# Two transformer layers with mixed attention, memory cross-attention and mixture of experts

A Trainium2 kernel in Tile, and a series of changes to it. Each change is traced through the code, then its result is given.

The kernel takes 256 tokens of width 1024 through a mixer, a cross-attention, a mixture of experts and a second attention layer, with the residual stream `h` kept in SBUF. `gemm` multiplies high and low float32r halves of activations and weights into PSUM tiles of tag `mm`, while transposes and small products use tag `sm`, each with 4 slots. In the expert part, eight groups of four experts consume 24 weight units each, and `ORDER` decides from which ring (`w1`, `w2`, `w3` or `ut`) each unit takes its slot. A loop over `n_over` handles experts with more than 32 tokens. Data dependencies and slot releases are tracked automatically, and `tc.issue_after` only shapes the order on one engine's queue.

## The kernel

This version passes the check below. Parts that the changes do not touch are left out, as marked.

~~~python
from contextlib import ExitStack, nullcontext
import numpy as np
import concourse.bass as bass
import concourse.tile as tile
from concourse import mybir
from concourse._compat import with_exitstack
F32 = mybir.dt.float32
F32R = mybir.dt.float32r
BF = mybir.dt.bfloat16
I32 = mybir.dt.int32
U8 = mybir.dt.uint8
OP = mybir.AluOpType
AF = mybir.ActivationFunctionType
AX = mybir.AxisListType
P = 128
T = 256
D = 1024
PSUM = bass.MemoryType.PSUM
NEG = -1e30
LAM_INIT = 0.8 - 0.6
PRIO = 400
V_MIX, V_CROSS, V_MEM, V_FFN, V_IN2, V_MEM2, V_MERGE = 0, 8, 16, 24, 32, 40, 48
V_DAQ, V_DAK, V_DAO, V_GLAO, V_CQ, V_CK = 72, 73, 74, 75, 76, 78
NVEC = 80
C_ID, C_U, C_IOTA, C_ROW, C_ONE, C_COS, C_SIN, C_CAUS = 0, 128, 256, 320, 321, 449, 577, 705
NCST = 961
M_TRI, M_BLK, M_MSK, M_PAIR = 0, 384, 640, 896
NMX = 898
def shape_constants():
# ... lines 30 to 33 left out
    L = (same & (i[:, None] <= i[None, :])).astype(np.float32)
# ... lines 35 to 58 left out
def tile_layers(ctx: ExitStack, tc: tile.TileContext, A, out, dbg=None, upto=99):
    nc = tc.nc
    V, S, PE, G, SP = nc.vector, nc.scalar, nc.tensor, nc.gpsimd, nc.sync
    R1, R2, R3, UT, K2A, K2B = 5, 6, 1, 8, 26, 31
    REUSE = dict(reuse_waits="tile")
    PAD_SMALL, PAD_MX, PAD_MOE = 96, 224, 96
    const = ctx.enter_context(tc.tile_pool(name="const", bufs=1))
    small = ctx.enter_context(tc.tile_pool(name="small", bufs=4))
    pads = ctx.enter_context(tc.tile_pool(name="pads", bufs=1))
    ring1 = ctx.enter_context(tc.tile_pool(name="ring1", bufs=1))
    utp = ctx.enter_context(tc.tile_pool(name="utp", bufs=1))
    wspf = ctx.enter_context(tc.tile_pool(name="wspf", bufs=1))
    pmm = ctx.enter_context(tc.tile_pool(name="pmm", bufs=4, space=PSUM))
    psm = ctx.enter_context(tc.tile_pool(name="psm", bufs=4, space=PSUM))
    st = {"ring2": None, "n": 0, "wls": [], "floor": 10 ** 9}
    ORDER = "222222uuuu11111uuu3u"
    def unit(dt=F32):
        if st["ring2"] is None:
            return ring1.tile([P, 2048], dt, tag="w1", name="w1", bufs=R1)
        r = ORDER[st["n"] % len(ORDER)]
        st["n"] += 1
        if r == "u":
            return ut((P, 2048), dt)
        if r == "1":
            return ring1.tile([P, 2048], dt, tag="w1", name="w1", bufs=R1)
        if r == "2":
            return st["ring2"].tile([P, 2048], dt, tag="w2", name="w2", bufs=R2)
        return st["ring3"].tile([P, 2048], dt, tag="w3", name="w3", bufs=R3)
    def pad(pool, nbytes):
        G.memset(pool.tile([P, nbytes // 4], F32, name="pad")[:, :1], 0.0)
    def mmp(shape=(P, 512)):
        return pmm.tile(list(shape), F32, tag="mm", name="mm")
    def smp(shape=(P, 512)):
        return psm.tile(list(shape), F32, tag="sm", name="sm")
    def tiny(n, dt=F32):
        return small.tile([P, n], dt, tag=f"t{n}", name=f"t{n}", bufs=8 if n < 32 else 3)
    def k2(shape=(P, 512), dt=F32):
        return st["k2"].tile(list(shape), dt, tag="k2", name="k2")
    def ut(shape=(P, 2048), dt=F32, name="ut"):
        return utp.tile(list(shape), dt, tag="ut", name=name, bufs=UT)
    class InOrder:
        def __init__(self, ps=None):
            self.last = None
            if ps is not None:
                V.memset(ps[(slice(None),) + (0,) * (len(ps.shape) - 2) + (slice(0, 1),)], 0.0)
        def __call__(self, *a, **k):
            with tc.issue_after(self.last.ins) if self.last else nullcontext():
                self.last = PE.matmul(*a, **k)
    def dump(name, ap):
        if dbg is not None and name in dbg:
            SP.dma_start(dbg[name], ap)
    def open_layer(n, k2n, wn):
        st["wsp"] = tc.alloc_tile_pool(name="wsp" + n, bufs=wn, **REUSE)
        st["k2"] = tc.alloc_tile_pool(name="k2" + n, bufs=k2n, **REUSE)
    def close_layer():
        for k in ("k2", "wsp"):
            st[k].release()
# ... lines 116 to 128 left out
    h = const.tile([P, 2, D], F32, name="h")
    cst = const.tile([P, NCST], F32, name="cst")
# ... lines 131 to 133 left out
    vec = const.tile([P, NVEC], F32, name="vec")
    S.dma_start(vec, A["vecT"])
    xT = ut((P, 8, T), name="xT")
    def load_T(t, src):
        return lambda d, n: SP.dma_start(t[:, d:d + n], src[:, d * T:(d + n) * T].rearrange("p (d t) -> p d t", d=n))
    us = w_units(A["w_in"], 0, 512, 0, 8, 2, load_T(xT, A["xT"]))
    mx = tc.alloc_tile_pool(name="mx", bufs=1, **REUSE)
    open_layer("a", K2A, 2)
    cstm = mx.tile([P, NMX + PAD_MX // 4], F32, name="cstm")[:, :NMX]
    wgr = mx.tile([P, 8, 32], F32, name="wgr")
    gw = mx.tile([P, 256], F32, name="gw")
    gb = mx.tile([P, 256], F32, name="gb")
    wrt = mx.tile([P, 320], F32, name="wrt")
    brt = const.tile([P, 40], F32, name="brt")
    lamv = mx.tile([P, 4, 64], F32, name="lamv")
# ... lines 149 to 153 left out
    U = cst[:, C_U:C_U + P]
    hb = const.tile([P, 26], F32, name="hb")
# ... lines 156 to 158 left out
    junk_a = const.tile([P, 512], BF, name="junk_a")
    def col(i):
        return vec[:, i:i + 1]
    def rsqrt(ss, mul, n, eps=1e-6):
# ... lines 163 to 179 left out
    def rsqrt2(x):
# ... lines 181 to 189 left out
        return y
    def row_ms(src):
        p = tiny(4)
        for b in range(2):
            S.activation(junk_a, src(0, b), AF.Square, scale=1 / 32, accum_out=p[:, 2 * b:2 * b + 1])
            V.scalar_tensor_tensor(junk_a, src(1, b), 1 / 1024, src(1, b), op0=OP.mult, op1=OP.mult,
                                   accum_out=p[:, 2 * b + 1:2 * b + 2])
        return p
    def row_stats(p):
        ss, ev = tiny(2), tiny(2)
        V.scalar_tensor_tensor(ss, p[:, 0:2], 1e-6, p[:, 2:4], op0=OP.add, op1=OP.add)
        G.tensor_scalar(ev, ss, 1e-6, None, op0=OP.mult)
        return rsqrt(ss, 1.0, 2, 0.0), ev
    def rows4(t=None):
        if t is not None:
            return lambda tt, b: t[:, tt, b * 512:(b + 1) * 512]
        ts = [[k2() for _ in range(2)] for _ in range(2)]
        return lambda tt, b: ts[tt][b]
    def load_rows(src):
        r = rows4()
        for tt in range(2):
            for b in range(2):
                SP.dma_start(r(tt, b), src[tt * P:(tt + 1) * P, b * 512:(b + 1) * 512])
        return r
# ... lines 214 to 226 left out
    def h_rs():
        ss = tiny(2)
        V.scalar_tensor_tensor(ss, hss["p"][:, 0:2], 1e-6, hss["p"][:, 2:4], op0=OP.add, op1=OP.add)
        return rsqrt2(ss)
    def scaled(xn, src, rs):
        for b in range(2):
            V.tensor_scalar(xn(0, b), src(0, b), rs[:, 0:1], None, op0=OP.mult)
            S.activation(xn(1, b), src(1, b), AF.Copy, scale=rs[:, 1:2])
        return xn
    def evac_split(hi, lo, ps, g=None):
        if g is None:
            S.activation(hi, ps, AF.Copy)
            V.tensor_tensor(lo, ps, hi.bitcast(F32), op=OP.subtract)
        else:
            st["ev"] = (S.activation(hi, ps, AF.Copy, scale=g),
                        V.scalar_tensor_tensor(lo, ps, g, hi.bitcast(F32), op0=OP.mult, op1=OP.subtract))
    def ut_pair():
        return ut((P, 8, T), F32R, "uh"), ut((P, 8, T), F32R, "ul")
    def feature_major(xn, v0, pair=None, qs=range(4)):
        uh, ul = pair or ut_pair()
        for q in qs:
            ps = smp((P, 2, T))
            for tt in range(2):
                for dd in range(2):
                    d = 2 * q + dd
                    PE.transpose(ps[:, dd, tt * P:(tt + 1) * P], xn(tt, d // 4)[:, d % 4 * P:(d % 4 + 1) * P], ident)
            for dd in range(2):
                d = 2 * q + dd
                evac_split(uh[:, d], ul[:, d], ps[:, dd], col(v0 + d))
        return uh, ul
    hsrc = rows4(h)
    def w_split(src, fill):
        d, n = src.shape[1:]
        if fill:
            wh = wspf.tile([P, d * n], F32R, tag="whf", name="whf", bufs=2)
            wl = wspf.tile([P, d * n], F32R, tag="wlf", name="wlf", bufs=2)
        else:
            wh = st["wsp"].tile([P, d * n], F32R, tag="whm", name="whm")
            wl = st["wsp"].tile([P, d * n], F32R, tag="wlm", name="wlm")
# ... lines 266 to 271 left out
        return wh, wl
    def gemm(uT, W, c0, n, form, fill=0, nd=8, ps=None, part=None, us=None, step=None, ends=None, first=None):
        uh, ul = uT
        lo, cnt = part or (0, nd)
        d0, d1 = ends or (0, nd - 1)
        nf = n // P if form == "B" else 0
        if ps is None:
            ps = [mmp((P, 2, T)) for _ in range(nf // 2)] if form == "B" else [mmp() for _ in range(2)]
        at = 0
        if us is None:
            us, at = w_units(W, c0, n, lo, cnt), lo
        step = 1 if fill else step or 2
        for k in range(0, cnt, step):
            if first:
                for dd in range(step):
                    first(lo + k + dd)
            wh, wl = w_split(us[(lo + k - at) // 4][:, (lo + k - at) % 4:(lo + k - at) % 4 + step], fill)
            ds_ = [lo + k + dd for dd in range(step)]
            if form == "A":
                for tt in range(2):
                    for dd, d in enumerate(ds_):
                        o, sl = ps[tt][:, :n], slice(tt * P, (tt + 1) * P)
                        PE.matmul(o, uh[:, d, sl], wh[:, dd], start=d == d0, stop=False)
                        PE.matmul(o, uh[:, d, sl], wl[:, dd], start=False, stop=False)
                        PE.matmul(o, ul[:, d, sl], wh[:, dd], start=False, stop=d == d1)
            else:
                for dd, d in enumerate(ds_):
                    for f in range(nf):
                        o, sl = ps[f // 2][:, f % 2], slice(f * P, (f + 1) * P)
                        PE.matmul(o, wh[:, dd, sl], uh[:, d], start=d == d0 and f % 2 == 0, stop=False,
                                  skip_group_check=True)
                        PE.matmul(o, wh[:, dd, sl], ul[:, d], start=False, stop=False, skip_group_check=True)
                        PE.matmul(o, wl[:, dd, sl], uh[:, d], start=False, stop=d == d1, skip_group_check=True)
        return ps
    class Filler:
        def __init__(self, uT, W, c0, form):
            self.a, self.form, self.ps, self.k = (uT, W, c0), form, None, 0
            self.us = w_units(W, c0, 512, 0, 8)
        def run(self, n=8):
            n = min(n, 8 - self.k)
            self.ps = gemm(*self.a, 512, self.form, fill=1, ps=self.ps, part=(self.k, n), us=self.us)
            self.k += n
    def gemm_res(uT, W, then=None, halves=(0, 1)):
        ps = [None, None]
        for half in halves:
            for blk in range(2):
                ps[blk] = gemm(uT, W, blk * 512, 512, "A", ps=ps[blk], part=(4 * half, 4),
                               ends=(4 * halves[0], 4 * halves[1] + 3))
        for blk in range(2):
            residual(ps[blk], blk)
            if then:
                then(blk)
    W_IN = A["w_in"]
    def split_T(pair, raw, v0):
        return lambda d: evac_split(pair[0][:, d], pair[1][:, d], raw[:, d], col(v0 + d))
# ... lines 327 to 335 left out
    SP.dma_start(cstm, A["cstm"])
    dqps = gemm(u1, W_IN, 0, 512, "B", us=us, step=1, first=split_T(u1, xT, V_MIX))
    ev = st["ev"]
    with tc.issue_after(ev[0].ins), tc.issue_after(ev[1].ins):
        rs1, ev1 = row_stats(row_ms(hsrc))
    msk = mx.tile([P, 256], U8, name="msk")
    G.tensor_copy(msk, cstm[:, M_MSK:M_MSK + 256])
    gps = smp()
    matmul = InOrder()
    for k in range(2):
        for i in range(2):
            for j in range(4):
                matmul(gps[32 * j:32 * j + 32, :T], wgr[:, 4 * k + j], u1[i][:, 4 * k + j].bitcast(F32), start=k + i == 0,
                       stop=k + i == 2, tile_position=(0, 32 * j))
    grT = mx.tile([P, T], F32, name="grT")
    V.tensor_copy(grT, gps[:, :T])
    dqT = [k2((P, 2, T)) for _ in range(2)]
    sqq = [k2((P, 2, T)) for _ in range(2)]
    for f in range(2):
        S.activation(sqq[f], dqps[f], AF.Square)
        V.tensor_scalar(dqT[f], dqps[f], col(V_DAQ), None, op0=OP.mult)
    st["wls"] = []
    dkps = gemm(u1, W_IN, 512, 512, "A")
    wl0 = st["wls"][0]
    zps = smp((P, 2, 256))
    for tt in range(2):
        PE.matmul(zps[:, tt], grT[:, tt * P:(tt + 1) * P], gw, start=True, stop=True)
    z, az = k2((P, 2, 256)), k2((P, 2, 256))
    with tc.issue_after(wl0.ins):
        for tt in range(2):
            V.scalar_tensor_tensor(z[:, tt], zps[:, tt], rs1[:, tt:tt + 1], gb, op0=OP.mult, op1=OP.add)
    V.scalar_tensor_tensor(az, z, -1.0, z, op0=OP.mult, op1=OP.max)
    S.activation(az, az, AF.Exp, scale=-1.0)
    S.activation(az, az, AF.Ln, bias=1.0)
    la = k2((P, 2, 256))
    V.scalar_tensor_tensor(la, z, 0.0, az, op0=OP.min, op1=OP.subtract)
    dump("la", la)
    SP.dma_start(lamv, bass.AP(tensor=A["lam"].tensor, offset=A["lam"].offset, ap=[[0, P], [64, 4], [1, 64]]))
    rq_ps = smp((P, 2, 4, 2))
    for f in range(2):
        for hh in range(2):
            for tt in range(2):
                PE.matmul(rq_ps[:, tt, 2 * f + hh], sqq[f][:, hh, tt * P:(tt + 1) * P],
                          cstm[:, M_PAIR:M_PAIR + 2], start=True, stop=True)
    ssk = tiny(16)
    for tt in range(2):
        sq = k2((P, 8, 64))
        S.activation(sq, dkps[tt].rearrange("p (a b) -> p a b", a=8), AF.Square)
        V.tensor_reduce(ssk[:, 8 * tt:8 * tt + 8], sq, axis=AX.X, op=OP.add)
    rqk = rsqrt([rq_ps.rearrange("p a b c -> p (a b c)"), ssk], 1.0 / 64, 16, ev1)
# ... lines 386 to 388 left out
    V.tensor_scalar(ns_q, rq, -0.125, None, op0=OP.mult)
    Ex = ut((P, 4, 2, T), name="Ex")
    for tt in range(2):
        for f in range(2):
# ... lines 393 to 396 left out
    e_pos, e_run, e_end, e_neg = Ex[:, 0], Ex[:, 1], Ex[:, 2], Ex[:, 3]
    qps = gemm(u1, W_IN, 1536, 512, "B")
    SP.dma_start(cst[:, P:], A["cst"][:, P:])
    kn_ = [k2((P, 8, 64)) for _ in range(2)]
    with tc.issue_after(st["wl"].ins):
# ... lines 402 to 404 left out
    Ub, ones_b = const.tile([P, P], BF, name="Ub"), const.tile([P, P], BF, name="ones_b")
# ... lines 406 to 413 left out
    def mem_T():
        mT.extend(ut_pair())
        for d in range(8):
            split_T(mT, memt, V_MEM)(d)
        mst.extend(row_stats(row_ms(memx)))
# ... lines 419 to 422 left out
    def mem_gemm(i, n=8):
        if i not in mf:
            mf[i] = Filler(mT, A["w_ckv"], i * 512, "A")
        mf[i].run(n)
    def mem_keys(blk):
# ... lines 428 to 436 left out
        for tt in range(2):
            G.tensor_tensor(kn_[tt], kn_[tt], rk[:, 2 * tt:2 * tt + 2, None].to_broadcast([P, 2, 256]), op=OP.mult)
    def mem_keys_T(blk):
        kn_ = mkn[blk]
        for hh in range(2):
            pt = smp((P, 2, T))
            for tt in range(2):
                for cc in range(2):
                    PE.transpose(pt[:, cc, tt * P:(tt + 1) * P], kn_[tt][:, hh, cc * P:(cc + 1) * P],
                                 ident)
            for cc in range(2):
                S.activation(kT[2 * blk + hh][:, cc], pt[:, cc], AF.Copy, scale=col(V_CK + cc))
    def mem_values(blk):
        ps = mf[2 + blk].ps
        if blk == 0:
            vvs.append(ut((P, 4, 512), name="vv"))
        for tt in range(2):
            S.activation(vvs[0][:, 2 * tt + blk], ps[tt], AF.Copy, scale=mst[0][:, tt:tt + 1])
# ... lines 455 to 462 left out
    R1t = mx.tile([P, T], F32, name="R1t")
# ... lines 464 to 469 left out
    lt = mx.tile([P, 64], F32, name="lt")
# ... lines 471 to 475 left out
    nlam = const.tile([P, 1], F32, name="nlam")
# ... lines 477 to 516 left out
    def diff_pT(tt):
        pT = []
        for kt in range(tt + 1):
            ps = smp((P, 4, P))
            for hd in range(4):
                PE.transpose(ps[:, hd], smt[tt][hd][0][:, kt * P:(kt + 1) * P], ident)
            p = k2((P, 4, P))
            S.activation(p, ps, AF.Copy)
            pT.append(p)
        pTd.append(pT)
# ... lines 527 to 648 left out
    ch = cl = None
    def cat(b, src, g, tt):
        ps = smp((P, 4, P))
        for hd in range(4):
            PE.transpose(ps[:, hd], src[:, hd], ident)
        sl = (slice(None), slice(4 * b, 4 * b + 4), slice(tt * P, (tt + 1) * P))
        evac_split(ch[sl], cl[sl], ps, g)
# ... lines 656 to 661 left out
    def uc_half(b):
        uc[:] = feature_major(hsrc, V_CROSS, uc or None, range(2 * b, 2 * b + 2))
    gemm_res((ch, cl), A["w_o"], uc_half, (1, 0))
    dump("h1", h)
    mem_keys_T(0)
    mem_gemm(1)
    evc = row_stats(hss["p"])[1]
# ... lines 669 to 671 left out
    for blk in range(2):
        ps = gemm(uc, A["w_cq"], blk * 512, 512, "B")
        for f in range(2):
            hd = 2 * blk + f
            x = k2((P, 2, T))
            S.activation(x, ps[f], AF.Square)
            for cc in range(2):
                V.tensor_scalar(qT[hd][:, cc], ps[f][:, cc], col(V_CQ + cc), None, op0=OP.mult)
            G.tensor_tensor(x[:, 0], x[:, 0], x[:, 1], op=OP.add)
            sq.append(x[:, 0])
    mem_keys_T(1)
    mem_gemm(2, 4)
    rq_ps = smp((P, 2, 4))
    for hd in range(4):
        for tt in range(2):
            PE.matmul(rq_ps[:, tt, hd:hd + 1], sq[hd][:, tt * P:(tt + 1) * P], ones[:, :1], start=True, stop=True)
    rq = rsqrt(rq_ps.rearrange("p a b -> p (a b)"), 1.0 / 256, 8, evc)
# ... lines 689 to 692 left out
    mem_values(0)
    es = ut((P, 4, 2, T), name="es")
    pt_in = [[None] * 2 for _ in range(4)]
    for hp in range(2):
        for tt in range(2):
            m2, s2, nb, r2 = tiny(2), tiny(2), tiny(2), tiny(2)
            ps = smp((P, 2, T))
            for hh in range(2):
                hd = 2 * hp + hh
                for cc in range(2):
                    PE.matmul(ps[:, hh], qT[hd][:, cc, tt * P:(tt + 1) * P], kT[hd][:, cc], start=cc == 0, stop=cc == 1)
            V.tensor_reduce(m2, ps, axis=AX.X, op=OP.max)
            V.tensor_tensor(nb, m2, ns_q[:, 4 * tt + 2 * hp:4 * tt + 2 * hp + 2], op=OP.mult)
            e = es[:, 2 * hp + tt]
            for hh in range(2):
# ... lines 708 to 717 left out
    for hd in range(4):
# ... lines 719 to 722 left out
        p = wspf.tile([P, 2, T], F32, tag="whf", name="p", bufs=2)
# ... lines 724 to 733 left out
    def by_chunk(t):
        return lambda tt, d: t[:, tt, d * P:(d + 1) * P]
    def rows_T(xfT, x, b):
        for q in range(2 * b, 2 * b + 2):
            ps = smp((P, 2, T))
            for tt in range(2):
                for dd in range(2):
                    d = 2 * q + dd
                    PE.transpose(ps[:, dd, tt * P:(tt + 1) * P], x(tt, d), ident)
            S.activation(xfT[:, 2 * q], ps[:, 0], AF.Copy, scale=col(V_FFN + 2 * q))
            V.tensor_scalar(xfT[:, 2 * q + 1], ps[:, 1], col(V_FFN + 2 * q + 1), None, op0=OP.mult)
    def logits(b):
        rows_T(xfT, by_chunk(h), b)
        if b == 0:
            lps.append(smp((P, 2, 40)))
        for d in range(4 * b, 4 * b + 4):
            for tt in range(2):
                st["busy"] = PE.matmul(lps[0][:, tt], xfT[:, d, tt * P:(tt + 1) * P], wrt[:, d * 40:(d + 1) * 40],
                                       start=d + tt == 0, stop=d == 7, skip_group_check=True)
    gemm_res((oh, ol), A["w_co"], logits)
    dump("h2", h)
    close_layer()
# ... lines 756 to 758 left out
    moeg = tc.alloc_tile_pool(name="moeg", bufs=1, **REUSE)
    moeb = tc.alloc_tile_pool(name="moeb", bufs=1, **REUSE)
    st["ring3"] = tc.alloc_tile_pool(name="ring3", bufs=1, **REUSE)
    st["ring2"] = tc.alloc_tile_pool(name="ring2", bufs=1, **REUSE)
    def mt(shape, name, dt=F32):
        return moeb.tile([P] + list(shape), dt, name=name)
    def bc(ap, n):
        return ap[:, :, None].to_broadcast([P, 2, n])
    xnt = moeg.tile([P, 2, D], F32, name="xn")
    rs = row_stats(hss["p"])[0]
    for b in range(2):
        for tt in range(2):
            S.activation(rows4(xnt)(tt, b), hsrc(tt, b), AF.Copy, scale=rs[:, tt:tt + 1])
    xn = by_chunk(xnt)
    idle = smp()
    for i in range(3):
        with tc.issue_after(st["busy"].ins):
            st["busy"] = PE.matmul(idle, ident, cst[:, :512], start=True, stop=True)
    lg = mt([2, 40], "lg")
    for tt in range(2):
        V.scalar_tensor_tensor(lg[:, tt], lps[0][:, tt], rs[:, tt:tt + 1], brt, op0=OP.mult, op1=OP.add)
    vals, vale = mt([2, 8], "vals"), mt([2, 8], "vale")
    G.memset(vals, 3e38)
    G.memset(vale, 3e38)
    pen, mle, ml2 = mt([2, 8], "pen"), mt([2, 32], "mle"), mt([2, 32], "ml2")
    V.tensor_reduce(vals[:, :, 0:1], lg[:, :, :4], axis=AX.X, op=OP.max)
    for tt in range(2):
        V.match_replace(pen[:, tt], vals[:, tt], lg[:, tt, :8], 1e37)
    V.tensor_scalar(pen, pen, 1e36, NEG, op0=OP.is_lt, op1=OP.mult)
    V.tensor_tensor(mle.rearrange("p a (g e) -> p a g e", g=4), lg[:, :, 8:].rearrange("p a (g e) -> p a g e", g=4),
                    pen[:, :, :4, None].to_broadcast([P, 2, 4, 8]), op=OP.add)
    top = mt([2, 8], "top")
    for tt in range(2):
        V.max(top[:, tt], mle[:, tt])
    V.tensor_copy(vale[:, :, :2], top[:, :, :2])
    for tt in range(2):
        V.match_replace(ml2[:, tt], vale[:, tt], mle[:, tt], 1e37)
    M = mt([2, 32], "M", BF)
    V.tensor_scalar(M, ml2, 1e36, None, op0=OP.is_gt)
    pps = smp((P, 2, 32))
    with tc.issue_after(st["busy"].ins):
        PE.matmul(pps[:, 0], Ub, M[:, 0], start=True, stop=True)
    PE.matmul(pps[:, 1], ones_b, M[:, 0], start=True, stop=False)
    PE.matmul(pps[:, 1], Ub, M[:, 1], start=False, stop=True)
    pos, over = mt([2, 32], "pos"), mt([2, 32], "over")
    V.scalar_tensor_tensor(pos, pps, 1.0, M, op0=OP.add, op1=OP.mult)
    sel = {}
    def gather(q, half):
        if half == 0:
            Dm = moeg.tile([P, 2, 4, 32], F32, tag="Dm", name="Dm", bufs=2)
# ... lines 809 to 811 left out
            sel[q] = (Dm, moeg.tile([P, 8, P], F32, tag="xg", name="xg", bufs=2))
        Dm, xg = sel[q]
        for d0 in (4 * half, 4 * half + 2):
            ps = smp((P, 2, P))
            for dd in range(2):
                for tt in range(2):
                    PE.matmul(ps[:, dd], xn(tt, d0 + dd), Dm[:, tt].rearrange("p e s -> p (e s)"),
                              start=tt == 0, stop=tt == 1)
            V.tensor_scalar(xg[:, d0], ps[:, 0], col(V_FFN + d0), None, op0=OP.mult)
            S.activation(xg[:, d0 + 1], ps[:, 1], AF.Copy, scale=col(V_FFN + d0 + 1))
    gather(0, 0)
    eg, se, pg = mt([2, 4], "eg"), mt([2], "se"), mt([2], "pg")
    V.tensor_tensor(eg, lg[:, :, :4], vals[:, :, 0:1].to_broadcast([P, 2, 4]), op=OP.subtract)
    S.activation(eg, eg, AF.Exp)
    V.tensor_reduce(se, eg, axis=AX.X, op=OP.add)
    gate, den = mt([2, 32], "gate"), mt([2], "den")
    V.tensor_tensor(gate, mle, vale[:, :, 0:1].to_broadcast([P, 2, 32]), op=OP.subtract)
    S.activation(gate, gate, AF.Exp)
    V.tensor_tensor(gate, gate, M, op=OP.mult)
    V.tensor_reduce(den, gate, axis=AX.X, op=OP.add)
    V.tensor_tensor(den, den, se, op=OP.mult)
    V.reciprocal(pg, den)
    V.tensor_tensor(gate, gate, bc(pg, 32), op=OP.mult)
    V.tensor_scalar(over, pos, 32.5, None, op0=OP.is_gt)
    V.tensor_tensor(over, over, gate, op=OP.mult)
    cps = smp((P, 64))
    for tt in range(2):
        PE.matmul(cps[:32, 0:1], M[:, tt], ones_b[:, :1], start=tt == 0, stop=tt == 1)
    flag = moeb.tile([32, 1], F32, name="flag")
# ... lines 841 to 843 left out
    ohr = moeb.tile([32, 32], F32, name="ohr")
    V.tensor_scalar(ohr, iota[:32], cps[:32, 0:1], flag, op0=OP.is_equal, op1=OP.mult)
    cps = smp((P, 64))
    PE.matmul(cps[:1, :32], cst[:32, C_ROW:C_ROW + 1], ohr, start=True, stop=True)
    PE.matmul(cps[:1, 32:33], flag, ones[:32, :1], start=True, stop=True)
    lst = moeb.tile([1, 33], I32, name="lst")
    pad(moeb, PAD_MOE)
    V.tensor_copy(lst, cps[:1, :33])
    loads, loaded = [], []
    def chained():
        return tc.issue_after(st["dma"].ins) if 0 < len(loaded) < len(ORDER) else nullcontext()
    def add_gu(q, k):
        def go(g, j):
            u = unit().rearrange("p (d n) -> p d n", d=4)
            with chained():
                st["dma"] = SP.dma_start(u, A[g][4 * q + j, 4 * k * P:(4 * k + 4) * P, :].rearrange("(p d) n -> p d n", p=P))
            return [u]
        loads.extend([lambda g=g, j=j: go(g, j) for g in ("w_e_gate", "w_e_up") for j in range(4)])
    PARTS = ((0, 512), (512, 256), (768, 256))
    def add_dn(q, k, fine):
        def src(j):
            return A["w_e_down"][4 * q + j, 2 * k * P:2 * (k + 1) * P, :].rearrange("(p c) n -> p (c n)", p=P)
        def go(j):
            u = unit()
            with chained():
                st["dma"] = SP.dma_start(u, src(j))
            return [u]
        def go_fine():
            us = [unit() for _ in range(4)]
            for c0, n in PARTS:
                for j in range(4):
                    SP.dma_start(us[j][:, 2 * c0:2 * (c0 + n)], src(j)[:, 2 * c0:2 * (c0 + n)])
            return us
        loads.extend([go_fine] if fine else [lambda j=j: go(j) for j in range(4)])
    for q in range(8):
        for k in range(2):
            add_gu(q, k)
        for k in range(2):
            add_dn(q, k, fine=q == 7 and k == 1)
    def fetch(n):
        while len(loaded) < n:
            loaded.extend(loads.pop(0)())
    def weights(n):
        st["i"] += n
        fetch(st["i"])
        return loaded[st["i"] - n:st["i"]]
    st["i"] = 0
    fetch(len(ORDER))
    def silu_mul(o, gp, up, t):
        S.activation(t, gp, AF.Tanh, scale=0.5)
        V.scalar_tensor_tensor(t, t, 1.0, gp, op0=OP.add, op1=OP.mult)
        V.scalar_tensor_tensor(o, t, 0.5, up, op0=OP.mult, op1=OP.mult)
    def experts(q):
        Dm, xg = sel[q]
        gp, up = mmp(), mmp()
        for k in range(2):
            for g, ps in enumerate((gp, up)):
                us = weights(4)
                for dd in range(4):
                    d = 4 * k + dd
                    for j in range(4):
                        PE.matmul(ps[32 * j:32 * j + 32], xg[:, d, 32 * j:32 * j + 32], us[j][:, dd],
# ... lines 906 to 910 left out
        t = wspf.tile([P, 512], F32, tag="whf", name="mt", bufs=2)
# ... lines 912 to 915 left out
        hT = moeg.tile([P, 4, P], F32, tag="hT", name="hT", bufs=1)
# ... lines 917 to 921 left out
        DT = moeg.tile([P, 2, P], F32, tag="DT", name="DT", bufs=1)
        V.tensor_copy(DT, ps)
        parts = PARTS if q == 7 else ((0, 512), (512, 512))
        dn = [mmp() for _ in parts]
        def down(us, k, cc, b):
            c = 2 * k + cc
            c0, n = parts[b]
            for j in range(4):
                w = us[j][:, 2 * c0:2 * (c0 + n)].rearrange("p (b c n) -> p c b n", c=2, n=256 if c0 else 512)[:, cc]
                PE.matmul(dn[b][32 * j:32 * j + 32, :n], hT[:, c, 32 * j:32 * j + 32], w, start=c == 0, stop=c == 3,
                          tile_position=(0, 32 * j))
        def rows(b):
            c0, n = parts[b]
            o = wspf.tile([P, 512], F32, tag="wlf", name="eo", bufs=2)
            S.activation(o[:, :n // 2], dn[b][:, :n // 2], AF.Copy)
            V.tensor_copy(o[:, n // 2:n], dn[b][:, n // 2:n])
            ps = []
            for tt in range(2):
                ps.append(smp())
                PE.matmul(ps[tt][:, :n], DT[:, tt], o[:, :n], start=True, stop=True)
            if q == 7:
                residual(ps, b, c0, n)
                u2r[:] = feature_major(hsrc, V_IN2, u2r or None, range(c0 // 256, (c0 + n) // 256))
            else:
                for tt in range(2):
                    hs = h[:, tt, c0:c0 + n]
                    V.tensor_tensor(hs, ps[tt], hs, op=OP.add)
        if q < 7:
            for k in range(2):
                us = weights(4)
                for cc in range(2):
                    for b in range(2):
                        down(us, k, cc, b)
            for b in range(2):
                rows(b)
        else:
            us = [weights(4), weights(4)]
            for b in range(3):
                for k in range(2):
                    for cc in range(2):
                        down(us[k], k, cc, b)
                rows(b)
    def overflow():
        xfT = ut((P, 8, T), name="xfo")
        ow = moeg.tile([P, 2, 512], F32, tag="xg", name="ow", bufs=2)
        hd_ = [wspf.tile([P, 2, T], F32, tag="wlf", name="eo", bufs=2) for _ in range(2)]
        for t in [xfT, ow] + hd_:
            G.memset(t[:, 0, :1], 0.0)
        n_over = nc.values_load(lst[0:1, 32:33], min_val=0, max_val=15)
        with tc.If(n_over > 0, preferred_fallthrough_block=False):
            with tc.For_i(0, n_over, 1) as i:
                e = nc.values_load(lst[0:1, bass.ds(i, 1)], min_val=0, max_val=31)
                for b in range(2):
                    rows_T(xfT, xn, b)
                gc = mt([2], "gc")
                V.tensor_copy(gc, over[:, :, bass.ds(e, 1)].rearrange("p a b -> p (a b)"))
                pss = [[mmp((P, 2, T)) for _ in range(2)] for _ in range(2)]
                for g, W in enumerate((A["w_e_gate"], A["w_e_up"])):
                    for k in range(4):
                        G.dma_start(ow, W[bass.ds(e, 1), (k // 2) * 512:(k // 2) * 512 + 512, :]
                                     .rearrange("o (p d) n -> p (o d) n", p=P)[:, k % 2 * 2:k % 2 * 2 + 2])
                        for dd in range(2):
                            d = 2 * k + dd
                            for c in range(4):
                                PE.matmul(pss[g][c // 2][:, c % 2], ow[:, dd, c * P:(c + 1) * P], xfT[:, d],
                                          start=d == 0 and c % 2 == 0, stop=d == 7, skip_group_check=True)
                for f in range(2):
                    silu_mul(hd_[f], pss[0][f], pss[1][f], hd_[f])
                dn = [[mmp() for _ in range(2)] for _ in range(2)]
                for c in range(4):
                    w = A["w_e_down"][bass.ds(e, 1), c // 2 * T:(c // 2 + 1) * T, :].rearrange("o (p c) n -> p (o c n)", c=2)
                    G.dma_start(ow[:, 0], w[:, c % 2 * 512:c % 2 * 512 + 512])
                    G.dma_start(ow[:, 1].rearrange("p (b n) -> p b n", b=2),
                                w[:, 1024:].rearrange("p (b c n) -> p b c n", b=2, c=2)[:, :, c % 2])
                    for tt in range(2):
                        for b in range(2):
                            PE.matmul(dn[tt][b], hd_[c // 2][:, c % 2, tt * P:(tt + 1) * P], ow[:, b], start=c == 0, stop=c == 3)
                for tt in range(2):
                    for b in range(2):
                        hs = h[:, tt, b * 512:(b + 1) * 512]
                        V.scalar_tensor_tensor(hs, dn[tt][b], gc[:, tt:tt + 1], hs, op0=OP.mult, op1=OP.add)
    m2 = {}
    def mem2_in():
        t = ut((P, 2, D))
        for tt in range(2):
            SP.dma_start(t[:, tt], A["mem_2"][tt * P:(tt + 1) * P])
        m2["x"] = rows4(t)
    def mem2_T():
        m2["T"] = feature_major(scaled(m2["x"], m2["x"], row_stats(row_ms(m2["x"]))[0]), V_MEM2)
    xkv = []
    def mem2_k():
        xkv.append(ut((P, 4, 512), name="xkv"))
        ps = gemm(m2["T"], A["w_mem_kv_2"], 0, 512, "B", fill=1)
        for f in range(2):
            S.activation(xkv[0][:, f], ps[f].rearrange("p a b -> p (a b)"), AF.Copy)
    def mem2_v():
        ps = gemm(m2["T"], A["w_mem_kv_2"], 512, 512, "A", fill=1)
        for tt in range(2):
            S.activation(xkv[0][:, 2 + tt], ps[tt], AF.Copy)
    u2r = []
    for q in range(8):
        experts(q)
        if 1 < q < 6:
            (mem2_in, mem2_T, mem2_k, mem2_v)[q - 2]()
        if q == 0:
            fetch(st["i"] + 12)
            overflow()
    dump("h3", h)
    xkT = [xkv[0][:, f].rearrange("p (a b) -> p a b", a=2) for f in range(2)]
    xv = [xkv[0][:, 2 + tt] for tt in range(2)]
    st["ring2"].release()
    st["ring3"].release()
    st["ring2"] = None
    moeb.release()
    moeg.release()
    if upto <= 3:
        return
    open_layer("b", K2B, 2)
    W2 = A["w_in_2"]
    rs2 = h_rs()
    V.tensor_scalar(rs2, rs2, -1.0 / 8192, None, op0=OP.mult)
    u2 = feature_major(scaled(rows4(), hsrc, rs2), V_IN2)
    trig = k2((P, 2, 2, 64))
    for tt in range(2):
        V.tensor_scalar(trig[:, 0, tt], cst[:, C_COS + 64 * tt:C_COS + 64 * tt + 64], rs2[:, tt:tt + 1], None, op0=OP.mult)
        V.tensor_scalar(trig[:, 1, tt], cst[:, C_SIN + 64 * tt:C_SIN + 64 * tt + 64], rs2[:, tt:tt + 1], None, op0=OP.mult)
    def rope(o, ps, tt, late=False):
        n = ps.shape[1]
        cos = trig[:, 0, tt] if late else cst[:, C_COS + 64 * tt:C_COS + 64 * tt + 64]
        sin = trig[:, 1, tt] if late else cst[:, C_SIN + 64 * tt:C_SIN + 64 * tt + 64]
        cos, sin = (t[:, None, :].to_broadcast([P, n, 64]) for t in (cos, sin))
        a, b = k2((P, n, 64)), k2((P, n, 64))
# ... lines 1054 to 1057 left out
    def heads(ps):
        return ps.rearrange("p (a b) -> p a b", b=64)
    def roped_T(c0):
        ps = gemm(u2, W2, c0, 512, "A")
        r = []
        for tt in range(2):
            o = k2((P, 8, 64))
            rope(o, heads(ps[tt]), tt)
            r.append(pairs_T(o))
        return r
    def pairs_T(o):
        pt = smp((P, 4, P))
        for p in range(4):
            PE.transpose(pt[:, p], o[:, 2 * p:2 * p + 2].rearrange("p a b -> p (a b)"), ident)
        x = k2((P, 4, P))
        S.activation(x, pt, AF.Copy)
        return x
# ... lines 1075 to 1114 left out
    def top64(tt, n):
        for _ in range(n):
            t8 = tiny(8)
            V.max(t8, accs[tt])
            V.match_replace(accs[tt], t8, accs[tt], -3e38)
    def top_mask(tt):
        nk = (tt + 1) * P
        V.tensor_scalar(dmask[tt], accs[tt], -2e38, NEG, op0=OP.is_ge, op1=OP.mult)
        V.tensor_tensor(dmask[tt], dmask[tt], cst[:, C_CAUS + 256 - nk:C_CAUS + 256], op=OP.min)
    def gate_T(c0):
        ps = gemm(u2, W2, c0, 512, "B")
        r = []
        for f in range(2):
            t = k2((P, 2, T))
            S.activation(t, ps[f], AF.Tanh, scale=0.5)
            V.scalar_tensor_tensor(t, t, 1.0, ps[f], op0=OP.add, op1=OP.mult)
            r.append(t)
        return r
    def split4(ps2, sg):
        yh = [k2((P, 2, T), F32R) for _ in range(2)]
        yl = [k2((P, 2, T), F32R) for _ in range(2)]
        for f in range(2):
            y = k2((P, 2, T))
            V.scalar_tensor_tensor(y, ps2[f], 0.5, sg[f], op0=OP.mult, op1=OP.mult)
            S.activation(yh[f], y, AF.Copy)
            V.tensor_tensor(yl[f], y, yh[f].bitcast(F32), op=OP.subtract)
        return yh, yl
    class Chunks:
        def __init__(self, ts):
            self.ts = ts
        def __getitem__(self, ix):
            p, d = ix[0], ix[1]
            return self.ts[d // 2][(p, d % 2) + tuple(ix[2:])]
# ... lines 1148 to 1196 left out
    def plain(c0):
        ps = gemm(u2, W2, c0, 512, "A")
        r = []
        for tt in range(2):
            x = k2()
            S.activation(x, ps[tt], AF.Copy)
            r.append(x)
        return r
# ... lines 1205 to 1298 left out
    for tt in range(2):
# ... lines 1300 to 1302 left out
        V.scalar_tensor_tensor(o, h[:, tt, 512:], rs[:, tt:tt + 1], gfin[:, 512:], op0=OP.mult, op1=OP.mult)
        SP.dma_start(out[tt * P:(tt + 1) * P, 512:], o)
    close_layer()
def pack(inputs):
    f = {k: np.asarray(v) for k, v in inputs.items()}
    c, m = shape_constants()
    row = lambda *n: [f[k].reshape(-1) for k in n]
    vecs = np.concatenate(row("norm_mix", "norm_cross", "norm_mem", "norm_ffn", "g_in_2", "g_mem_2", "b_merge_2",
                              "da_q_norm", "da_q_norm", "da_k_norm", "da_k_norm", "da_out_norm", "gla_out_norm",
                              "cross_q_norm", "cross_k_norm")).reshape(NVEC, P)
    woven = lambda w, c: w.reshape(32, -1, c, P, w.shape[-1]).transpose(0, 1, 3, 2, 4).reshape(w.shape)
    chunks = lambda w: np.ascontiguousarray(w.reshape(8, P, -1).transpose(1, 0, 2).reshape(P, -1))
    feature = lambda x: x.T.reshape(8, P, T).transpose(1, 0, 2).reshape(P, -1)
    a = {
        "x": f["x"][0], "mem": f["mem"][0], "mem_2": f["mem_2"][0],
        "xT": feature(f["x"][0]), "memT": feature(f["mem"][0]), "vecT": vecs.T, "cst": c, "cstm": m,
        "lam": np.concatenate([f[k] for k in ("lambda_q1", "lambda_k1", "lambda_q2", "lambda_k2")], 0),
        "gw": np.tile(np.pad(f["gla_gate_w"][0], ((0, 16), (0, 0))), (4, 1)), "gb": f["gla_gate_b"],
        "w_gr": chunks(np.pad(f["w_in"][0][:, 3072:3088], ((0, 0), (0, 16)))),
        "w_rt": chunks(np.concatenate([f["w_group"][0], np.zeros((D, 4), np.float32), f["w_expert"][0]], 1)),
        "b_rt": np.concatenate([f["b_group"][0], np.full(4, -3e38, np.float32), f["b_expert"][0]])[None],
        "g_final": f["g_final_2"][None],
    }
    for k in ("w_in", "w_o", "w_cq", "w_ckv", "w_co", "w_e_gate", "w_e_up", "w_e_down", "w_in_2", "w_mem_kv_2",
              "w_up_moba_2", "w_up_dsa_2", "w_up_cross_2", "w_out_2"):
        a[k] = f[k][0]
    for k in ("w_e_gate", "w_e_up"):
        a[k] = woven(a[k], 4)
    w = a["w_e_down"].reshape(32, 2, 2, P, D).transpose(0, 1, 3, 2, 4)
    a["w_e_down"] = np.concatenate([w[..., i:j].reshape(32, 2, P, -1) for i, j in ((0, 512), (512, 768), (768, D))],
                                   -1).reshape(32, 512, D)
    return {k: np.ascontiguousarray(v) for k, v in a.items()}
_INS = ("x", "mem", "mem_2", "xT", "memT", "vecT", "cst", "cstm", "lam", "gw", "gb", "w_gr", "w_rt", "b_rt", "g_final",
        "w_in", "w_o", "w_cq", "w_ckv", "w_co", "w_e_gate", "w_e_up", "w_e_down", "w_in_2", "w_mem_kv_2",
        "w_up_moba_2", "w_up_dsa_2", "w_up_cross_2", "w_out_2")
def kernel(**inputs):
    import concourse.bacc as bacc
    from concourse.bass_utils import run_bass_kernel_spmd
    arrays = pack(inputs)
    nc = bacc.Bacc("TRN2", target_bir_lowering=False, num_devices=1)
    A = {k: nc.dram_tensor(k, arrays[k].shape, mybir.dt.from_np(arrays[k].dtype), kind="ExternalInput").ap()
         for k in _INS}
    out = nc.dram_tensor("out", (T, D), F32, kind="ExternalOutput").ap()
    with tile.TileContext(nc) as tc:
        tile_layers(tc, A, out)
    r = run_bass_kernel_spmd(nc, [{k: arrays[k] for k in _INS}], core_ids=[0])
    return r.results[0]["out"].reshape(1, T, D)
~~~

## The check

Each version is built for the chip and then run in the instruction-level simulator with its race detector on. The run must end, and the outputs must be finite and agree with the reference within bounds. A version can fail by a data race (a PSUM bank conflict among them), a semaphore race, a deadlock, NaN or inf, wrong values, a read of memory that it has not written, or a refusal by the build. The simulator fills memory that was never written with NaN and refuses most reads of bytes that still belong to an earlier tile. Tile gives a tile its slot at its first write; tiles of one tag take their slots in the order in which the code first writes them, while other ready work may be reordered; a deadlock over slots is found when the kernel is built.

## Change 1, to the kernel above

~~~diff
--- before.py
+++ after.py
@@ -81,9 +81,13 @@
             return ut((P, 2048), dt)
         if r == "1":
             return ring1.tile([P, 2048], dt, tag="w1", name="w1", bufs=R1)
-        if r == "2":
-            return st["ring2"].tile([P, 2048], dt, tag="w2", name="w2", bufs=R2)
         return st["ring3"].tile([P, 2048], dt, tag="w3", name="w3", bufs=R3)
+    def unit_pair():
+        if ORDER[st["n"] % len(ORDER)] + ORDER[(st["n"] + 1) % len(ORDER)] == "22":
+            st["n"] += 2
+            t = st["ring2"].tile([P, 4096], F32, tag="w2", name="w2", bufs=R2 // 2)
+            return t, [t[:, :2048], t[:, 2048:]]
+        return None, [unit(), unit()]
     def pad(pool, nbytes):
         G.memset(pool.tile([P, nbytes // 4], F32, name="pad")[:, :1], 0.0)
     def mmp(shape=(P, 512)):
@@ -852,29 +856,26 @@
     loads, loaded = [], []
     def chained():
         return tc.issue_after(st["dma"].ins) if 0 < len(loaded) < len(ORDER) else nullcontext()
+    def go(src):
+        t, us = unit_pair()
+        for u, w in [(t, src)] if t is not None else zip(us, (src[:, :2048], src[:, 2048:])):
+            with chained():
+                st["dma"] = SP.dma_start(u, w)
+        return us
     def add_gu(q, k):
-        def go(g, j):
-            u = unit().rearrange("p (d n) -> p d n", d=4)
-            with chained():
-                st["dma"] = SP.dma_start(u, A[g][4 * q + j, 4 * k * P:(4 * k + 4) * P, :].rearrange("(p d) n -> p d n", p=P))
-            return [u]
-        loads.extend([lambda g=g, j=j: go(g, j) for g in ("w_e_gate", "w_e_up") for j in range(4)])
+        loads.extend([lambda g=g, j=j: [u.rearrange("p (d n) -> p d n", d=4) for u in go(A[g][2 * q + j, k])]
+                      for g in ("w_gate_2", "w_up_2") for j in range(2)])
     PARTS = ((0, 512), (512, 256), (768, 256))
     def add_dn(q, k, fine):
         def src(j):
             return A["w_e_down"][4 * q + j, 2 * k * P:2 * (k + 1) * P, :].rearrange("(p c) n -> p (c n)", p=P)
-        def go(j):
-            u = unit()
-            with chained():
-                st["dma"] = SP.dma_start(u, src(j))
-            return [u]
         def go_fine():
-            us = [unit() for _ in range(4)]
+            us = [u for _ in range(2) for u in unit_pair()[1]]
             for c0, n in PARTS:
                 for j in range(4):
                     SP.dma_start(us[j][:, 2 * c0:2 * (c0 + n)], src(j)[:, 2 * c0:2 * (c0 + n)])
             return us
-        loads.extend([go_fine] if fine else [lambda j=j: go(j) for j in range(4)])
+        loads.extend([go_fine] if fine else [lambda j=j: go(A["w_down_2"][2 * q + j, k]) for j in range(2)])
     for q in range(8):
         for k in range(2):
             add_gu(q, k)
@@ -1009,20 +1010,28 @@
     def mem2_T():
         m2["T"] = feature_major(scaled(m2["x"], m2["x"], row_stats(row_ms(m2["x"]))[0]), V_MEM2)
     xkv = []
-    def mem2_k():
-        xkv.append(ut((P, 4, 512), name="xkv"))
-        ps = gemm(m2["T"], A["w_mem_kv_2"], 0, 512, "B", fill=1)
-        for f in range(2):
-            S.activation(xkv[0][:, f], ps[f].rearrange("p a b -> p (a b)"), AF.Copy)
-    def mem2_v():
-        ps = gemm(m2["T"], A["w_mem_kv_2"], 512, 512, "A", fill=1)
-        for tt in range(2):
-            S.activation(xkv[0][:, 2 + tt], ps[tt], AF.Copy)
+    def mem2_kv(i):
+        if i == 0:
+            xkv.append(ut((P, 4, 512), name="xkv"))
+        u = unit()
+        SP.dma_start(u, A["w_mem_kv_2"][i])
+        us = u.rearrange("p (d n) -> p d n", d=8)
+        if i < 2:
+            ps = gemm(m2["T"], None, 0, 256, "B", fill=1, us=[us[:, :4], us[:, 4:]])
+            S.activation(xkv[0][:, i], ps[0].rearrange("p a b -> p (a b)"), AF.Copy)
+        else:
+            ps = gemm(m2["T"], None, 0, 256, "A", fill=1, us=[us[:, :4], us[:, 4:]])
+            for tt in range(2):
+                S.activation(xkv[0][:, 2 + tt, (i - 2) * 256:(i - 1) * 256], ps[tt][:, :256], AF.Copy)
     u2r = []
     for q in range(8):
         experts(q)
-        if 1 < q < 6:
-            (mem2_in, mem2_T, mem2_k, mem2_v)[q - 2]()
+        if q == 1:
+            mem2_in()
+        if q == 2:
+            mem2_T()
+        if 2 < q < 7:
+            mem2_kv(q - 3)
         if q == 0:
             fetch(st["i"] + 12)
             overflow()
@@ -1326,15 +1335,18 @@
     for k in ("w_in", "w_o", "w_cq", "w_ckv", "w_co", "w_e_gate", "w_e_up", "w_e_down", "w_in_2", "w_mem_kv_2",
               "w_up_moba_2", "w_up_dsa_2", "w_up_cross_2", "w_out_2"):
         a[k] = f[k][0]
+    a["w_mem_kv_2"] = a["w_mem_kv_2"].reshape(8, P, 4, 256).transpose(2, 1, 0, 3).reshape(4, P, 2048)
     for k in ("w_e_gate", "w_e_up"):
         a[k] = woven(a[k], 4)
     w = a["w_e_down"].reshape(32, 2, 2, P, D).transpose(0, 1, 3, 2, 4)
     a["w_e_down"] = np.concatenate([w[..., i:j].reshape(32, 2, P, -1) for i, j in ((0, 512), (512, 768), (768, D))],
                                    -1).reshape(32, 512, D)
+    for k in ("gate", "up", "down"):
+        a[f"w_{k}_2"] = a["w_e_" + k].reshape(16, 2, 2, P, 2048).transpose(0, 2, 3, 1, 4).reshape(16, 2, P, 4096)
     return {k: np.ascontiguousarray(v) for k, v in a.items()}
 _INS = ("x", "mem", "mem_2", "xT", "memT", "vecT", "cst", "cstm", "lam", "gw", "gb", "w_gr", "w_rt", "b_rt", "g_final",
-        "w_in", "w_o", "w_cq", "w_ckv", "w_co", "w_e_gate", "w_e_up", "w_e_down", "w_in_2", "w_mem_kv_2",
-        "w_up_moba_2", "w_up_dsa_2", "w_up_cross_2", "w_out_2")
+        "w_in", "w_o", "w_cq", "w_ckv", "w_co", "w_e_gate", "w_e_up", "w_e_down", "w_gate_2", "w_up_2", "w_down_2", "w_in_2",
+        "w_mem_kv_2", "w_up_moba_2", "w_up_dsa_2", "w_up_cross_2", "w_out_2")
 def kernel(**inputs):
     import concourse.bacc as bacc
     from concourse.bass_utils import run_bass_kernel_spmd
~~~

The change loads expert weights in pairs through `unit_pair`, from repacked arrays, and splits the second memory's key/value projection into four `mem2_kv` steps whose weights come from `unit()`. Two things are to be checked: whether every tile that `unit()` hands out at its `ORDER` position has a slot free when it is written, and whether the repacked `w_gate_2`, `w_up_2`, `w_down_2` and `w_mem_kv_2` match their readers' slices.

Each `go` advances `st["n"]` by 2, and four groups of 24 units bring it to 96 when `experts(3)` ends. `mem2_kv(0)` then calls `unit()` once, at position 96 % 20 = 16, a "u", which leaves 97. The first `us = weights(4)` of `experts(4)` asks for positions 17, 18 and then 19, 0. These read "u3" and "u2", so `unit_pair` passes all four to `unit()`. `unit()` has no branch for "2" left, so position 0 falls through to `st["ring3"]`, where position 18 also went. `us[1]` and `us[3]` are both `w3` tiles, and `R3` is 1.

The matmuls run `dd` outside and `j` inside, into the one bank of `gp`, in code order. `us[1]` keeps the slot until `dd` is 3. Before that, `dd` 0 with `j` 3 must read `us[3]`, whose load waits for that slot. The circle is closed.

The repacking matches its readers: pair `2 * q + j` holds experts 4q+2j and 4q+2j+1 in halves of 2048, and `w_mem_kv_2[i]` holds eight chunks of 256 columns.

Verdict: it deadlocks.

Result: the version deadlocked.

~~~text
DeadlockException: Deadlock detected!
Tile Dm_4163 (needed by I-4164, InstTensorTensor from kernel.py::814) is waiting for a slot of tag 'Dm' (without tag= or offset=, a tile's tag is its name) of pool 'moeg' (bufs=2); all of that tag's slots are held by Dm_3578, Dm_3868.
Tile w3_3829 (needed by I-3831, InstDMACopy from kernel.py::863) is waiting for a slot of tag 'w3' (without tag= or offset=, a tile's tag is its name) of pool 'ring3' (bufs=1); all of that tag's slots are held by w3_3825.
Tile ut_3910 (needed by I-3912, InstDMACopy from kernel.py::863) is waiting for a slot of tag 'ut' (without tag= or offset=, a tile's tag is its name) of pool 'utp' (bufs=8); all of that tag's slots are held by uh_3490, ul_3491, ut_3824, ut_3828, ut_3887, ut_3890, ut_3891, xkv_3737.
[cut]
~~~

## Change 2, to the kernel above

~~~diff
--- before.py
+++ after.py
@@ -81,9 +81,13 @@
             return ut((P, 2048), dt)
         if r == "1":
             return ring1.tile([P, 2048], dt, tag="w1", name="w1", bufs=R1)
-        if r == "2":
-            return st["ring2"].tile([P, 2048], dt, tag="w2", name="w2", bufs=R2)
         return st["ring3"].tile([P, 2048], dt, tag="w3", name="w3", bufs=R3)
+    def unit_pair():
+        if ORDER[st["n"] % len(ORDER)] + ORDER[(st["n"] + 1) % len(ORDER)] == "22":
+            st["n"] += 2
+            t = st["ring2"].tile([P, 4096], F32, tag="w2", name="w2", bufs=R2 // 2)
+            return t, [t[:, :2048], t[:, 2048:]]
+        return None, [unit(), unit()]
     def pad(pool, nbytes):
         G.memset(pool.tile([P, nbytes // 4], F32, name="pad")[:, :1], 0.0)
     def mmp(shape=(P, 512)):
@@ -852,29 +856,26 @@
     loads, loaded = [], []
     def chained():
         return tc.issue_after(st["dma"].ins) if 0 < len(loaded) < len(ORDER) else nullcontext()
+    def go(src):
+        t, us = unit_pair()
+        for u, w in [(t, src)] if t is not None else zip(us, (src[:, :2048], src[:, 2048:])):
+            with chained():
+                st["dma"] = SP.dma_start(u, w)
+        return us
     def add_gu(q, k):
-        def go(g, j):
-            u = unit().rearrange("p (d n) -> p d n", d=4)
-            with chained():
-                st["dma"] = SP.dma_start(u, A[g][4 * q + j, 4 * k * P:(4 * k + 4) * P, :].rearrange("(p d) n -> p d n", p=P))
-            return [u]
-        loads.extend([lambda g=g, j=j: go(g, j) for g in ("w_e_gate", "w_e_up") for j in range(4)])
+        loads.extend([lambda g=g, j=j: [u.rearrange("p (d n) -> p d n", d=4) for u in go(A[g][2 * q + j, k])]
+                      for g in ("w_gate_2", "w_up_2") for j in range(2)])
     PARTS = ((0, 512), (512, 256), (768, 256))
     def add_dn(q, k, fine):
         def src(j):
             return A["w_e_down"][4 * q + j, 2 * k * P:2 * (k + 1) * P, :].rearrange("(p c) n -> p (c n)", p=P)
-        def go(j):
-            u = unit()
-            with chained():
-                st["dma"] = SP.dma_start(u, src(j))
-            return [u]
         def go_fine():
-            us = [unit() for _ in range(4)]
+            us = [u for _ in range(2) for u in unit_pair()[1]]
             for c0, n in PARTS:
                 for j in range(4):
                     SP.dma_start(us[j][:, 2 * c0:2 * (c0 + n)], src(j)[:, 2 * c0:2 * (c0 + n)])
             return us
-        loads.extend([go_fine] if fine else [lambda j=j: go(j) for j in range(4)])
+        loads.extend([go_fine] if fine else [lambda j=j: go(A["w_down_2"][2 * q + j, k]) for j in range(2)])
     for q in range(8):
         for k in range(2):
             add_gu(q, k)
@@ -1009,20 +1010,28 @@
     def mem2_T():
         m2["T"] = feature_major(scaled(m2["x"], m2["x"], row_stats(row_ms(m2["x"]))[0]), V_MEM2)
     xkv = []
-    def mem2_k():
-        xkv.append(ut((P, 4, 512), name="xkv"))
-        ps = gemm(m2["T"], A["w_mem_kv_2"], 0, 512, "B", fill=1)
-        for f in range(2):
-            S.activation(xkv[0][:, f], ps[f].rearrange("p a b -> p (a b)"), AF.Copy)
-    def mem2_v():
-        ps = gemm(m2["T"], A["w_mem_kv_2"], 512, 512, "A", fill=1)
-        for tt in range(2):
-            S.activation(xkv[0][:, 2 + tt], ps[tt], AF.Copy)
+    def mem2_kv(i):
+        if i == 0:
+            xkv.append(ut((P, 4, 512), name="xkv"))
+        u = ut()
+        SP.dma_start(u, A["w_mem_kv_2"][i])
+        us = u.rearrange("p (d n) -> p d n", d=8)
+        if i < 2:
+            ps = gemm(m2["T"], None, 0, 256, "B", fill=1, us=[us[:, :4], us[:, 4:]])
+            S.activation(xkv[0][:, i], ps[0].rearrange("p a b -> p (a b)"), AF.Copy)
+        else:
+            ps = gemm(m2["T"], None, 0, 256, "A", fill=1, us=[us[:, :4], us[:, 4:]])
+            for tt in range(2):
+                S.activation(xkv[0][:, 2 + tt, (i - 2) * 256:(i - 1) * 256], ps[tt][:, :256], AF.Copy)
     u2r = []
     for q in range(8):
         experts(q)
-        if 1 < q < 6:
-            (mem2_in, mem2_T, mem2_k, mem2_v)[q - 2]()
+        if q == 1:
+            mem2_in()
+        if q == 2:
+            mem2_T()
+        if 2 < q < 7:
+            mem2_kv(q - 3)
         if q == 0:
             fetch(st["i"] + 12)
             overflow()
@@ -1326,15 +1335,18 @@
     for k in ("w_in", "w_o", "w_cq", "w_ckv", "w_co", "w_e_gate", "w_e_up", "w_e_down", "w_in_2", "w_mem_kv_2",
               "w_up_moba_2", "w_up_dsa_2", "w_up_cross_2", "w_out_2"):
         a[k] = f[k][0]
+    a["w_mem_kv_2"] = a["w_mem_kv_2"].reshape(8, P, 4, 256).transpose(2, 1, 0, 3).reshape(4, P, 2048)
     for k in ("w_e_gate", "w_e_up"):
         a[k] = woven(a[k], 4)
     w = a["w_e_down"].reshape(32, 2, 2, P, D).transpose(0, 1, 3, 2, 4)
     a["w_e_down"] = np.concatenate([w[..., i:j].reshape(32, 2, P, -1) for i, j in ((0, 512), (512, 768), (768, D))],
                                    -1).reshape(32, 512, D)
+    for k in ("gate", "up", "down"):
+        a[f"w_{k}_2"] = a["w_e_" + k].reshape(16, 2, 2, P, 2048).transpose(0, 2, 3, 1, 4).reshape(16, 2, P, 4096)
     return {k: np.ascontiguousarray(v) for k, v in a.items()}
 _INS = ("x", "mem", "mem_2", "xT", "memT", "vecT", "cst", "cstm", "lam", "gw", "gb", "w_gr", "w_rt", "b_rt", "g_final",
-        "w_in", "w_o", "w_cq", "w_ckv", "w_co", "w_e_gate", "w_e_up", "w_e_down", "w_in_2", "w_mem_kv_2",
-        "w_up_moba_2", "w_up_dsa_2", "w_up_cross_2", "w_out_2")
+        "w_in", "w_o", "w_cq", "w_ckv", "w_co", "w_e_gate", "w_e_up", "w_e_down", "w_gate_2", "w_up_2", "w_down_2", "w_in_2",
+        "w_mem_kv_2", "w_up_moba_2", "w_up_dsa_2", "w_up_cross_2", "w_out_2")
 def kernel(**inputs):
     import concourse.bacc as bacc
     from concourse.bass_utils import run_bass_kernel_spmd
~~~

The change loads expert weights in pairs through `unit_pair`, from repacked arrays, and splits the second memory's key/value projection into four `mem2_kv` steps whose weights come from `ut()`. Two things are to be checked: whether every "2" in `ORDER` is consumed by `unit_pair` and never by `unit()`, and whether the eight `ut` slots suffice for `m2["T"]`, `xkv`, the `mem2_kv` weights and the expert units.

`ORDER` has 20 entries, with "2" at positions 0 to 5. Each `go` moves `st["n"]` by 2 and `go_fine` by 4. `mem2_kv` calls `ut()` and hands `gemm` its `us`, so it moves the count by nothing. `st["n"]` stays even, pairs start at 0, 2 and 4, and `unit_pair` takes all six "2" as three `w2` tiles of 4096 in `R2 // 2` = 3 slots. `unit()` meets only "u", "1" and "3".

Each `weights(4)` batch starts at a multiple of 4, and the five batches of a cycle hold 0, 2, 2, 1 and 3 `ut` tiles. In groups 2 and 3, the `mem2_in` tile or `m2["T"]` holds at most two slots. In groups 4 to 6, `m2["T"]` holds two slots and `xkv` one, so 6 of 8 are needed. A `mem2_kv` weight comes between groups: 2 + 1 + 1 = 4. `mem2_kv(3)` is the last reader of `m2["T"]`. At `q == 7`, `xkv`, the four units at positions 6 to 9 and the `u2r` pair make 7. These counts stay within the eight slots and slots of one tag are granted in code order, so here each `ut` tile waits only for earlier work.

Verdict: it passes the check.

Result: the version passed the check.

## Change 3, to the kernel above

~~~diff
--- before.py
+++ after.py
@@ -956,7 +956,7 @@
                 rows(b)
         else:
             us = [weights(4), weights(4)]
-            for b in range(3):
+            for b in range(2):
                 for k in range(2):
                     for cc in range(2):
                         down(us[k], k, cc, b)
@@ -968,38 +968,34 @@
         for t in [xfT, ow] + hd_:
             G.memset(t[:, 0, :1], 0.0)
         n_over = nc.values_load(lst[0:1, 32:33], min_val=0, max_val=15)
-        with tc.If(n_over > 0, preferred_fallthrough_block=False):
-            with tc.For_i(0, n_over, 1) as i:
-                e = nc.values_load(lst[0:1, bass.ds(i, 1)], min_val=0, max_val=31)
-                for b in range(2):
-                    rows_T(xfT, xn, b)
-                gc = mt([2], "gc")
-                V.tensor_copy(gc, over[:, :, bass.ds(e, 1)].rearrange("p a b -> p (a b)"))
-                pss = [[mmp((P, 2, T)) for _ in range(2)] for _ in range(2)]
-                for g, W in enumerate((A["w_e_gate"], A["w_e_up"])):
-                    for k in range(4):
-                        G.dma_start(ow, W[bass.ds(e, 1), (k // 2) * 512:(k // 2) * 512 + 512, :]
-                                     .rearrange("o (p d) n -> p (o d) n", p=P)[:, k % 2 * 2:k % 2 * 2 + 2])
-                        for dd in range(2):
-                            d = 2 * k + dd
-                            for c in range(4):
-                                PE.matmul(pss[g][c // 2][:, c % 2], ow[:, dd, c * P:(c + 1) * P], xfT[:, d],
-                                          start=d == 0 and c % 2 == 0, stop=d == 7, skip_group_check=True)
-                for f in range(2):
-                    silu_mul(hd_[f], pss[0][f], pss[1][f], hd_[f])
-                dn = [[mmp() for _ in range(2)] for _ in range(2)]
-                for c in range(4):
-                    w = A["w_e_down"][bass.ds(e, 1), c // 2 * T:(c // 2 + 1) * T, :].rearrange("o (p c) n -> p (o c n)", c=2)
-                    G.dma_start(ow[:, 0], w[:, c % 2 * 512:c % 2 * 512 + 512])
-                    G.dma_start(ow[:, 1].rearrange("p (b n) -> p b n", b=2),
-                                w[:, 1024:].rearrange("p (b c n) -> p b c n", b=2, c=2)[:, :, c % 2])
-                    for tt in range(2):
-                        for b in range(2):
-                            PE.matmul(dn[tt][b], hd_[c // 2][:, c % 2, tt * P:(tt + 1) * P], ow[:, b], start=c == 0, stop=c == 3)
+        with tc.For_i(0, n_over, 1) as i:
+            e = nc.values_load(lst[0:1, bass.ds(i, 1)], min_val=0, max_val=31)
+            for b in range(2):
+                rows_T(xfT, xn, b)
+            gc = mt([2], "gc")
+            V.tensor_copy(gc, over[:, :, bass.ds(e, 1)].rearrange("p a b -> p (a b)"))
+            pss = [[mmp((P, 2, T)) for _ in range(2)] for _ in range(2)]
+            for g, W in enumerate((A["w_e_gate"], A["w_e_up"])):
+                for k in range(4):
+                    G.dma_start(ow, W[bass.ds(e, 1), (k // 2) * 512:(k // 2) * 512 + 512, :]
+                                 .rearrange("o (p d) n -> p (o d) n", p=P)[:, k % 2 * 2:k % 2 * 2 + 2])
+                    for dd in range(2):
+                        d = 2 * k + dd
+                        for c in range(4):
+                            PE.matmul(pss[g][c // 2][:, c % 2], ow[:, dd, c * P:(c + 1) * P], xfT[:, d],
+                                      start=d == 0 and c % 2 == 0, stop=d == 7, skip_group_check=True)
+            for f in range(2):
+                silu_mul(hd_[f], pss[0][f], pss[1][f], hd_[f])
+            dn = [[mmp() for _ in range(2)] for _ in range(2)]
+            for c in range(4):
+                G.dma_start(ow, A["w_e_down"][bass.ds(e, 1), c * P:(c + 1) * P, :].rearrange("o p (b n) -> p (o b) n", b=2))
                 for tt in range(2):
                     for b in range(2):
-                        hs = h[:, tt, b * 512:(b + 1) * 512]
-                        V.scalar_tensor_tensor(hs, dn[tt][b], gc[:, tt:tt + 1], hs, op0=OP.mult, op1=OP.add)
+                        PE.matmul(dn[tt][b], hd_[c // 2][:, c % 2, tt * P:(tt + 1) * P], ow[:, b], start=c == 0, stop=c == 3)
+            for tt in range(2):
+                for b in range(2):
+                    hs = h[:, tt, b * 512:(b + 1) * 512]
+                    V.scalar_tensor_tensor(hs, dn[tt][b], gc[:, tt:tt + 1], hs, op0=OP.mult, op1=OP.add)
     m2 = {}
     def mem2_in():
         t = ut((P, 2, D))
~~~

The change runs the last expert group's down-projection loop over `range(2)`, drops the `tc.If` around the overflow loop, and loads each overflow `w_e_down` chunk with one DMA. Two things are to be checked: whether the calls of `rows(b)` at `q == 7` cover every column range in `PARTS`, for both `h` and `u2r`, and whether the new load into `ow` follows the layout that `pack` gives `w_e_down`.

`PARTS` has three entries, starting at columns 0, 512 and 768, and at `q == 7` `parts` is `PARTS`. `for b in range(2)` calls `rows(0)` and `rows(1)`, so `residual` reaches column 767 and `feature_major` runs over `range(0, 2)` and `range(2, 3)`. Its step 3, which writes chunks 6 and 7 of `uh` and `ul`, never runs. The pair comes from `ut_pair`, in slots that expert units used before, so 2 KiB of each 8 KiB row still belong to an earlier `ut` tile. `gemm`, whose operand form this pair has, reads `uh[:, d]` up to `d` 7 and meets those bytes at `d` 6. A chip would multiply leftover weights there. Columns 768 to 1023 of `h` also lack the last group's output.

`pack` interleaves `w_e_down`: row 2p of a 256-row block holds the first 512 columns of both `c`, and row 2p+1 holds the rest. The new load takes rows `c * P:(c + 1) * P` as plain rows. This second fault gives only wrong values, when `n_over` exceeds 0, and shows at the final comparison; the refused read ends the run earlier.

Verdict: it reads memory that it has not written, or goes out of bounds.

Result: the version read memory that it had not written, or went out of bounds.

~~~text
RuntimeError: Attempt to read data for sbuf tensor uh_4802 (id: 714) accessed memory that's potentially conflicting with
  - ut_4660 (line 98, id: 690)
~~~

## Change 4, to the kernel above

~~~diff
--- before.py
+++ after.py
@@ -361,15 +361,20 @@
     for tt in range(2):
         PE.matmul(zps[:, tt], grT[:, tt * P:(tt + 1) * P], gw, start=True, stop=True)
     z, az = k2((P, 2, 256)), k2((P, 2, 256))
-    with tc.issue_after(wl0.ins):
-        for tt in range(2):
-            V.scalar_tensor_tensor(z[:, tt], zps[:, tt], rs1[:, tt:tt + 1], gb, op0=OP.mult, op1=OP.add)
+    for tt in range(2):
+        V.scalar_tensor_tensor(z[:, tt], zps[:, tt], rs1[:, tt:tt + 1], gb, op0=OP.mult, op1=OP.add)
     V.scalar_tensor_tensor(az, z, -1.0, z, op0=OP.mult, op1=OP.max)
     S.activation(az, az, AF.Exp, scale=-1.0)
     S.activation(az, az, AF.Ln, bias=1.0)
     la = k2((P, 2, 256))
     V.scalar_tensor_tensor(la, z, 0.0, az, op0=OP.min, op1=OP.subtract)
     dump("la", la)
+    dqT = [k2((P, 2, T)) for _ in range(2)]
+    sqq = [k2((P, 2, T)) for _ in range(2)]
+    for f in range(2):
+        S.activation(sqq[f], dqps[f], AF.Square)
+        V.tensor_scalar(dqT[f], dqps[f], col(V_DAQ), None, op0=OP.mult)
+    dkps = gemm(u1, W_IN, 512, 512, "A")
     SP.dma_start(lamv, bass.AP(tensor=A["lam"].tensor, offset=A["lam"].offset, ap=[[0, P], [64, 4], [1, 64]]))
     rq_ps = smp((P, 2, 4, 2))
     for f in range(2):
@@ -679,7 +684,8 @@
                 V.tensor_scalar(qT[hd][:, cc], ps[f][:, cc], col(V_CQ + cc), None, op0=OP.mult)
             G.tensor_tensor(x[:, 0], x[:, 0], x[:, 1], op=OP.add)
             sq.append(x[:, 0])
-    mem_keys_T(1)
+        if blk == 0:
+            mem_keys_T(1)
     mem_gemm(2, 4)
     rq_ps = smp((P, 2, 4))
     for hd in range(4):
~~~

The change drops the `wl0` ordering on `z`, adds a block after `la` that computes `dqT`, `sqq` and `dkps`, and calls `mem_keys_T(1)` inside the `blk` loop. Two things are to be checked: whether the `k2` and `mm` slots suffice for that block beside the same-named tiles already computed above it, and whether `mkn[1]` and the `sm` slots are ready for `mem_keys_T(1)` at its new place.

`K2A` gives 26 `k2` slots and `pmm` has 4 `mm` slots. The added block rebinds `dqT` and `sqq` before any line reads their first four tiles, so each of those is released after its own write, and only the second four stay live. `dqps` holds two `mm` slots until the added lines have read it. The first `dkps` holds the other two only until its last matmul, since every reader now takes the second. The second `gemm` therefore waits only for earlier work and forms the same products. `z` depends on `zps`, `rs1` and `gb`, which are tracked; `tc.issue_after(wl0.ins)` carried no data.

`mem_keys_T(1)` stands directly behind the loop in the kernel. All that lies between that place and its new one is the body for `blk` 1, fully printed, and it fills neither `mkn` nor `kT`; so `mkn[1]` is already there. The call takes two `pt` tiles of 4 `sm` slots, each released after two `S.activation` copies, and the loop body takes no `sm` tile. The score matmuls read `kT[2]` and `kT[3]` later.

Verdict: it passes the check.

Result: the version passed the check.
